# A change to a kernel

A Trainium2 kernel in Tile. Each change is traced through the code before it is run; then its result is given, and at the end why.

## The inputs

From the reference program:

~~~python
D_MODEL = 2048
BATCH = 1
SEQ = 512
DEPTH = 1
D_SSM = D_MODEL
SSM_HEAD_DIM = 64
N_SSM_HEADS = D_SSM // SSM_HEAD_DIM
SSM_GROUPS = 4
D_STATE = 128
CONV_WIDTH = 4
CONV_PAD = (2, 1)
CHUNK = 128
D_XBC = D_SSM + 2 * SSM_GROUPS * D_STATE
N_ATTN_HEADS = D_MODEL // 128
QK_NOPE_DIM = 128
QK_ROPE_DIM = 64
V_HEAD_DIM = 128
D_ATTN = N_ATTN_HEADS * V_HEAD_DIM
Q_LORA = 3 * D_MODEL // 8
KV_LORA = D_MODEL // 4
Q_BLOCK = 128
ROPE_THETA = 10000.0
EPS = 1e-6
D_IN = D_SSM + D_XBC + 2 * N_SSM_HEADS + Q_LORA + KV_LORA + QK_ROPE_DIM + D_ATTN + 2 * D_MODEL
kernel_name = "bidir_hybrid_ssd_mla_gated_merge"
_drawn_inputs = setup_inputs
def setup_inputs(seed: int = 0) -> dict:
    key = jax.random.key(seed)
    ks = jax.random.split(key, 24)
    f32 = jnp.float32
    def nrm(k, shape, fan_in):
        return jax.random.normal(k, shape, f32) * (fan_in ** -0.5)
    def gain(k, shape):
        return 1.0 + 0.02 * jax.random.normal(k, shape, f32)
    def a_log(k):
        return jnp.log(jax.random.uniform(k, (DEPTH, N_SSM_HEADS), f32, minval=1.0, maxval=16.0))
    def dt_bias(k):
        lo, hi = math.log(0.001), math.log(0.1)
        dt = jnp.exp(jax.random.uniform(k, (DEPTH, N_SSM_HEADS), f32) * (hi - lo) + lo)
        return dt + jnp.log(-jnp.expm1(-dt))
    x = jax.random.normal(ks[0], (BATCH, SEQ, D_MODEL), f32)
    offsets = jax.random.randint(ks[1], (BATCH, 1), 0, 4096, dtype=jnp.int32)
    positions = (jnp.arange(SEQ, dtype=jnp.int32)[None, :] + offsets).astype(jnp.int32)
    return {
        "x": x,
        "positions": positions,
        "norm_w": gain(ks[2], (DEPTH, D_MODEL)),
        "w_in": nrm(ks[3], (DEPTH, D_MODEL, D_IN), D_MODEL),
        "conv_w": nrm(ks[4], (DEPTH, CONV_WIDTH, D_XBC), CONV_WIDTH),
        "conv_b": 0.02 * jax.random.normal(ks[5], (DEPTH, D_XBC), f32),
        "a_log_fwd": a_log(ks[6]),
        "a_log_bwd": a_log(ks[7]),
        "dt_bias_fwd": dt_bias(ks[8]),
        "dt_bias_bwd": dt_bias(ks[9]),
        "d_skip": gain(ks[10], (DEPTH, N_SSM_HEADS)),
        "ssm_norm_w": gain(ks[11], (DEPTH, D_SSM)),
        "q_norm_w": gain(ks[12], (DEPTH, Q_LORA)),
        "w_uq": nrm(ks[13], (DEPTH, Q_LORA, N_ATTN_HEADS * (QK_NOPE_DIM + QK_ROPE_DIM)), Q_LORA),
        "kv_norm_w": gain(ks[14], (DEPTH, KV_LORA)),
        "w_ukv": nrm(ks[15], (DEPTH, KV_LORA, N_ATTN_HEADS * (QK_NOPE_DIM + V_HEAD_DIM)), KV_LORA),
        "w_proj_ssm": nrm(ks[16], (DEPTH, D_SSM, D_MODEL), D_SSM),
        "w_proj_attn": nrm(ks[17], (DEPTH, D_ATTN, D_MODEL), D_ATTN),
        "w_out": nrm(ks[18], (DEPTH, D_MODEL, D_MODEL), D_MODEL),
        "final_norm_w": gain(ks[19], (D_MODEL,)),
    }
def setup_inputs(seed=0):
    import zlib
    import numpy as np
    out = dict(_drawn_inputs(seed))
    spreads = {}
    factors = {'norm_w': 3.88,
     'conv_b': 29.896,
     'd_skip': 64.0,
     'ssm_norm_w': 49.088,
     'q_norm_w': 8.0,
     'w_uq': 2.819,
     'kv_norm_w': 8.0,
     'final_norm_w': 8.487}
    for name, (base, spread) in spreads.items():
        noise = np.random.default_rng([zlib.crc32(name.encode()), seed]).standard_normal(out[name].shape)
        drawn = base * np.exp(spread * noise) if base else spread * noise
        out[name] = __import__('jax').numpy.asarray(drawn.astype(out[name].dtype))
    for name, factor in factors.items():
        out[name] = (out[name] * factor).astype(out[name].dtype)
    return out
~~~

## The kernel

This version passes the check below. Parts that the changes do not touch are left out, as marked.

~~~python
import math
from collections import deque
import numpy as np
import concourse.bacc as bacc
import concourse.bass as bass
import concourse.tile as tile
from concourse import mybir
from concourse.bass_utils import run_bass_kernel_spmd
F32 = mybir.dt.float32
F32R = mybir.dt.float32r
I32 = mybir.dt.int32
AF = mybir.ActivationFunctionType
ALU = mybir.AluOpType
AX = mybir.AxisListType
P = 128
D = 2048
SEQ = 512
# ... lines 18 to 28 left out
C_SSM, C_XBC, C_DT, C_QA, C_KVA, C_KR, C_ZA, C_GS, C_GA = 0, 2048, 5120, 5184, 5952, 6464, 6528, 8576, 10624
# ... lines 30 to 34 left out
V_NORM, V_CW, V_CB, V_SN, V_QN, V_KN, V_DTB, V_ALOG = 0, 16, 112, 136, 152, 158, 162, 163
# ... lines 36 to 39 left out
def _split_const(v, bits):
    parts, rest = [], v
    for b in bits:
# ... lines 43 to 45 left out
        parts.append(part)
        rest -= part
    parts.append(float(np.float32(rest)))
    return parts
PI_PARTS = _split_const(TWO_PI, (11, 11))
MAGIC = 1.5 * 2.0 ** 23
AHEAD = 60
LOAD_AHEAD = 160
def build(tc, a):
# ... lines 55 to 57 left out
    def open_pool(name, bufs=1, side="left", **kw):
# ... lines 59 to 62 left out
    def close_pool(name):
        opened.pop(name).__exit__(None, None, None)
    manual = tc.manual_schedule(engines={mybir.EngineType.PE})
    manual.__enter__()
    cm_ps = tc.tile_pool(name="ps", bufs=1, space=bass.MemoryType.PSUM)
    ps = cm_ps.__enter__()
# ... lines 69 to 73 left out
    gp = open_pool("gp")
    wp = open_pool("wp")
# ... lines 76 to 85 left out
    xbc_d = [[scratch(f"xbc_d{g}_{i}") for i in range(6)] for g in range(GROUPS)]
    qkv_d = [scratch(f"qkv_d{i}") for i in range(10)]
    rq_d, rkv_d = scratch("rq_d"), scratch("rkv_d")
    zs_d, gs_d, ga_d, ms_d = ([[scratch(f"{n}{t}_{b}") for b in range(4)] for t in range(TT)]
# ... lines 90 to 92 left out
    h_d = {w: scratch(f"h_{w}", 2048) for w in ("x21", "S3")}
    OPS = ("x11", "x12", "x21", "x22", "S1", "S2", "S3", "S4")
    yn_d, o_d = ({w: scratch(f"{n}_{w}", 2048) for w in OPS} for n in ("yn", "o"))
# ... lines 96 to 105 left out
    def mm(n="mm"):
        return ps.tile([P, SEQ], F32, tag="mm", bufs=3, name=n)
    def pa(n="pa"):
        return ps.tile([P, SEQ], F32, tag="pa", bufs=2, name=n)
    def pb(n="pb"):
        return ps.tile([P, SEQ], F32, tag="pb", bufs=2, name=n)
    def pc(n="pc"):
        return ps.tile([P, SEQ], F32, tag="pc", bufs=1, name=n)
    ahead = [0]
    def wchunk(src, n):
        with tc.high_priority(offset=ahead[0]):
            raw = wp.tile([P, 1024], F32, tag="wraw", bufs=3, name="wraw")[:, :n]
            nc.sync.dma_start(raw, src)
            h = wp.tile([P, 1024], F32R, tag="wh", bufs=3, name="wh")[:, :n]
            l = wp.tile([P, 1024], F32R, tag="wl", bufs=3, name="wl")[:, :n]
            act.copy(h, raw)
            (dve if ahead[0] else pool).tensor_sub(l, raw, h.bitcast(F32))
        return h, l
    def mm3(out, wh, wl, xh, xl, start, stop):
        pe.matmul(out, wh, xh, start=start, stop=False)
        pe.matmul(out, wh, xl, start=False, stop=False)
        pe.matmul(out, wl, xh, start=False, stop=stop)
    def gemm(out, chunks, xh, xl):
        total = sum(c[2] for c in chunks)
        for src, k0, nk in chunks:
            h, l = wchunk(src, nk * P)
            for k in range(nk):
                mm3(out, h[:, k * P:(k + 1) * P], l[:, k * P:(k + 1) * P],
                    xh[:, k0 + k, :], xl[:, k0 + k, :], k0 + k == 0, k0 + k == total - 1)
# ... lines 135 to 153 left out
    for t in range(TT):
# ... lines 155 to 165 left out
        for i in range(2):
            cs = slice(i * D // 2, (i + 1) * D // 2)
            if t >= TT - 2 and i == 1:
                act.activation(xt[:, cs], xt[:, cs], AF.Copy, scale=r)
            else:
                dve.tensor_scalar_mul(xt[:, cs], xt[:, cs], r)
        xs_t.append(xt)
    tps = [mm(), mm(), mm(), pa(), pa(), pb(), pb(), pc()]
    def x_turn(k, t):
        pe.transpose(tps[k % 8][:, t * P:(t + 1) * P], xs_t[t][:, k * P:(k + 1) * P], ident)
    def x_out(k):
        nw = vec[:, V_NORM + k:V_NORM + k + 1]
        act.activation(h_h[:, k, :], tps[k % 8], AF.Copy, scale=nw)
# ... lines 179 to 185 left out
    for k in range(8):
        tps[k] = (mm, mm, mm, pa, pa, pb, pb, pc)[k]()
# ... lines 188 to 193 left out
    def in_gemm(tile_i, n="mm"):
        return gemm(mm(n), win(tile_i), h_h, h_l)
# ... lines 196 to 203 left out
    for _ in range(5):
# ... lines 205 to 208 left out
    ahead[0] = AHEAD
# ... lines 210 to 214 left out
    def dt_make(new):
# ... lines 216 to 220 left out
        tc.keep_in_program_order(act.activation(an, vec[0:64, V_ALOG:V_ALOG + 1], AF.Exp))
# ... lines 222 to 239 left out
    def dt_turn():
        tp = pb()
# ... lines 242 to 246 left out
    def dt_sums():
        sm = pa()
# ... lines 249 to 252 left out
        tot = pb()
# ... lines 254 to 257 left out
    def r_sum(sq, n, new):
        rp = pc("rp")
        pe.matmul(rp, ones, sq, start=True, stop=True)
        vv = new("vv")
        dve.tensor_scalar(vv, rp, 1.0 / n, EPS, ALU.mult, ALU.add)
        return small_rsqrt(vv, SEQ, new)
    class Fill:
        def __init__(self):
            self.q = deque()
            self.done = set()
        def add(self, key, gen):
            self.q.append((key, gen))
        def step(self):
            key, gen = self.q[0]
            try:
                return next(gen)
            except StopIteration:
                self.q.popleft()
# ... lines 276 to 283 stand in the diff
        def all(self):
            while self.q:
                self.step()
    def run(gen):
        for _ in gen:
            pass
    def gemm_steps(out, chunks, xh, xl):
        total = sum(c[2] for c in chunks)
        for src, k0, nk in chunks:
            h, l = wchunk(src, nk * P)
            for k in range(nk):
                mm3(out, h[:, k * P:(k + 1) * P], l[:, k * P:(k + 1) * P],
                    xh[:, k0 + k, :], xl[:, k0 + k, :], k0 + k == 0, k0 + k == total - 1)
                yield 3
    fill = Fill()
    def st(name):
        return gp.tile([P, SEQ], F32, tag="st", bufs=3, name=name)
    def conv_silu(pst, ch, o, new):
        w = lambda k: vec[:, V_CW + ch * CW + k:V_CW + ch * CW + k + 1]
        acc = new("cacc")
        act.activation(acc, pst, AF.Identity, bias=vec[:, V_CB + ch:V_CB + ch + 1], scale=w(2))
# ... lines 305 to 309 left out
    def xbc_gen(g, i, new):
        p_ = mm("xbc")
        yield from gemm_steps(p_, win(T_XBC + 6 * g + i), h_h, h_l)
        put(xbc_d[g][i], conv_silu(p_, (4 * g + i, 16 + g, 20 + g)[max(0, i - 3)], st("xbc"), new))
    def za_gen(i):
        p_ = mm("za")
        yield from gemm_steps(p_, win(T_ZA + i), h_h, h_l)
        g_ = st("za")
        act.activation(g_, p_, AF.Silu)
        put(za_d[i], g_)
    def qkv_gen(i, sq, new):
        p_ = mm("qkv")
        yield from gemm_steps(p_, win(T_QKV + i), h_h, h_l)
        g_ = st("qkv")
# ... lines 324 to 331 left out
    def split_into(hi_, lo_, raw, sign=1):
        if sign == 1:
            act.copy(hi_, raw)
            dve.tensor_sub(lo_, raw, hi_.bitcast(F32))
        else:
            act.activation(hi_, raw, AF.Copy, scale=-1.0)
            dve.scalar_tensor_tensor(lo_, raw, -1.0, hi_.bitcast(F32), ALU.mult, ALU.subtract)
    def view4(t):
        return t.rearrange("p (k t) -> p k t", k=4)
    def raw_load(src, q):
        t = wp.tile([P, 1024], F32, tag="wraw", bufs=3, name="xraw")
        nc.sync.dma_start(t, src[:, q * 1024:(q + 1) * 1024])
        return t
    class Ops:
        def __init__(self, src):
            self.src, self.raws, self.view = src, {}, {}
        def load(self, which):
            self.raws[which] = [raw_load(self.src[which], q) for q in range(2)]
        def split(self, which, op):
            for q, t in enumerate(self.raws.pop(which)):
                ks = slice(4 * q, 4 * q + 4)
                split_into(op[:, 0, ks], op[:, 1, ks], view4(t), -1 if which == "S2" else 1)
            self.view[which] = lambda s, j, i: op[:, s, j, i * P:(i + 1) * P]
    def w_load(t, w, cp, kh, cb, m):
        with tc.high_priority(offset=LOAD_AHEAD):
            nc.sync.dma_start(t, a[w][cp, kh, cb, m])
        return t
    def w_more(t, w, cp, kh, cb, m, ahead_=AHEAD):
        with tc.high_priority(offset=ahead_):
            pool.dma_start(t, a[w][cp, kh, cb, m], accum_op=ALU.add)
    def w_split(raw):
        with tc.high_priority(offset=AHEAD):
            h = wp.tile([P, 1024], F32R, tag="wh", bufs=3, name="wh")
            l = wp.tile([P, 1024], F32R, tag="wl", bufs=3, name="wl")
            split_into(h, l, raw)
        return h, l
    def w_tile(tag):
        with tc.high_priority(offset=LOAD_AHEAD):
            if tag == "w":
                return wp.tile([P, 1024], F32, tag="wraw", bufs=3, name="wraw")
            return cols.tile([P, 1024], F32, tag=tag, bufs=4, name=tag)
    def sum_tile(tag):
        if tag == "kk" or tag == "u" and kk:
            return kk.tile([P, SEQ], F32, tag="kk", bufs=2, name=tag)
        return part_.tile([P, SEQ], F32, tag=tag, bufs=2, name=tag)
    def evict(banks, tag):
        out = []
        with tc.high_priority(offset=AHEAD):
            for b in banks:
                out.append(sum_tile(tag))
                act.copy(out[-1], b)
        return out
    later = deque()
    def after(n, f):
        later.append([n, f])
    def product_done():
        for e in later:
# ... lines 389 to 401 stand in the diff
            if extra:
                extra(m, raw)
            if pre and m == 2:
                pre()
            for i in range(2):
                for jj in range(2):
                    j = 2 * m + jj
                    xh, xl = op(0, j, i), op(1, j, i)
                    wh, wl = (t[:, jj * 512:(jj + 1) * 512] for t in (h, l))
                    pe.matmul(bs[i], xh, wh, start=(j == 0), stop=False)
# ... lines 412 to 419 stand in the diff
        def __init__(self, w, ops, r, done, fetch=None, hooks=None):
            self.w, self.ops, self.r, self.done = w, ops, r, done
            self.fetch, self.hooks = fetch or (lambda t, b: None), hooks or {}
        def hook(self, cp, name):
            for f in self.hooks.get((cp, name), ()):
                f()
        def op(self, which):
            return self.ops.view[which]
        def pre(self, t0, b):
            return lambda: [self.fetch(t0 + i, b) for i in range(2)]
        def minus_r(self, out, x, y):
            (dve.tensor_sub if self.r == 1 else dve.tensor_add)(out, x, y)
        def r_sum(self, out, x, y):
            if self.r == 1:
                dve.tensor_add(out, x, y)
            else:
                dve.scalar_tensor_tensor(out, x, -1.0, y, ALU.mult, ALU.subtract)
        def first(self, cp, name):
            return product(name, self.op("x11"), lambda m: w_load(w_tile("w"), self.w, cp, 0, 0, m))
        def second(self, cp, p1, out, extra=None, name="P2"):
            C = yield from product(name, self.op("x12"), lambda m: w_load(w_tile("w"), self.w, cp, 1, 0, m), extra,
                                   self.pre(0, 2 * cp))
            for i in range(2):
                o = out(i)
                (dve.tensor_add if self.r == 1 else dve.tensor_sub)(o, p1[i], C[i])
                self.done(i, 2 * cp, o)
        def head(self):
            a = evict((yield from self.first(0, "P1")), "p1")
# ... lines 448 to 469 stand in the diff
                with tc.high_priority(offset=AHEAD):
                    dve.tensor_add(raw, raw, Y[m])
# ... lines 472 to 494 stand in the diff
            A = yield from product("P7", self.op("S3"), lambda m: Y[m], None, self.pre(2, 2 * cp + 1))
            for i in range(2):
                self.minus_r(p5[i], p5[i], A[i])
                self.done(2 + i, 2 * cp + 1, p5[i])
                dve.tensor_add(u[i], u[i], A[i])
            self.hook(cp, "P7")
            A = yield from product("P4", self.op("x22"), lambda m: X[m], None, self.pre(2, 2 * cp))
            for i in range(2):
                self.r_sum(u[i], u[i], A[i])
                self.done(2 + i, 2 * cp, u[i])
            self.hook(cp, "P4")
    h_ops = Ops(h_d)
# ... lines 507 to 509 left out
    s_op = {w: so.tile([P, 2, 8, 256], F32R, name=w) for w in ("S1", "S2", "S4")}
    def h_sums(q):
# ... lines 512 to 520 left out
        x21, x22 = whole("x21", 1, 0), whole("x22", 1, 1)
        put(h_d["x21"][:, cs], x21)
        dve.tensor_sub(x22, x21, x22)
        keep("S1", x22)
        x11 = whole("x11", 0, 0)
        s3 = sxq("s3")
        dve.tensor_sub(s3, x11, x21)
        put(h_d["S3"][:, cs], s3)
        dve.tensor_sub(x11, x22, x11)
        keep("S2", x11)
        x12 = whole("x12", 0, 1)
        dve.tensor_add(x12, x12, x11)
        keep("S4", x12)
    for i in range(6):
        run(xbc_gen(0, (4, 5, 0, 1, 2, 3)[i], sxt))
        if i in (1, 3):
            h_sums(i // 2)
    dt_make(sxd)
    close_pool("sx")
    def h_part(which, t0, q):
# ... lines 541 to 549 stand in the diff
        h_ops.view[w] = lambda s, j, i, k0=k0, t0=t0: (h_h, h_l)[s][:, k0 + j, t0 + i * P:t0 + (i + 1) * P]
    wx = open_pool("wx", reuse_waits="tile")
    cols = part_ = wx
    for tag, n, w in (("X", 4, 1024), ("p1", 2, SEQ), ("p5", 2, SEQ), ("u", 2, SEQ), ("pad", 2, SEQ), ("Y", 4, 1024)):
        for _ in range(n):
            wx.tile([P, w], F32, tag=tag, bufs=n, name=f"{tag}_place")
    kk = None
    def gate(f, dst):
        def done(t, b, o):
            act.activation(o, o, f)
            put(dst[t][b], o)
        return done
    def h_back():
        h_ops.raws["x21"] = []
        for q in range(2):
            t = w_tile("Y")
            nc.sync.dma_start(t, h_d["x21"][:, q * 1024:(q + 1) * 1024])
# ... lines 567 to 572 stand in the diff
            run(p_.pair(cp))
    close_pool("wx")
    close_pool("so")
    sp = open_pool("sp", reuse_waits="tile")
    scn = sp.tile([P, 2 * SEQ], F32, name="scn")
    act.dma_start(scn, a["scn"])
    scan_f, scan_b = scn[:, :SEQ], scn[:, SEQ:]
    dsk = sp.tile([P, P], F32, name="dsk")[:, :NH]
# ... lines 581 to 603 left out
    def add_fill(kind, n):
        for _ in range(n):
            if kind == "za":
                fill.add("za", za_gen(za_left.pop(0)))
            else:
                i = qkv_left.pop(0)
                fill.add("qkv", qkv_gen(i, sq_q if i < 6 else sq_kv, tmp2))
    def rsqrt1(v):
        return small_rsqrt(v, 1, lambda n: hi.tile([P, 1], F32, tag={"rt": "mx", "rr": "nm"}[n], bufs=4, name=n))
    def y_norm(c, g, y):
        z = st("z")
        nc.sync.dma_start(z, zs_d[c][g])
        dve.tensor_mul(y, y, z)
# ... lines 617 to 623 stand in the diff
            pe.transpose(tp[:, i * P:(i + 1) * P], y[:, i * P:(i + 1) * P], ident)
        for i in range(4):
            k = 4 * g + i
            act.activation(y[:, i * P:(i + 1) * P], tp[:, i * P:(i + 1) * P], AF.Copy,
                           scale=vec[:, V_SN + k:V_SN + k + 1] if g < 2 else vneg[:, k - 8:k - 7])
        d = yn_d[f"x{c // 2 + 1}{g // 2 + 1}"].rearrange("p (k t) -> p k t", k=8)
        put(d[:, 4 * (g % 2):4 * (g % 2) + 4, c % 2 * P:(c % 2 + 1) * P], y.rearrange("p (k t) -> p k t", k=4))
    turns = deque()
    def ssd_group(g):
# ... lines 633 to 641 left out
        def transposed(src):
            tp = pb()
# ... lines 644 to 651 left out
            def f():
                tp = transposed(xs)
                act.copy(xT[:, :, ct * P:(ct + 1) * P], tp.rearrange("p (c k) -> p c k", c=TT))
            return f
        if g:
            fill.until(("xbc", g))
        nc.sync.dma_start(BT, xbc_d[g][4])
        nc.sync.dma_start(CT, xbc_d[g][5])
        xss = []
        for ct in range(4):
            xss.append(tmp2("xs"))
            nc.sync.dma_start(xss[ct], xbc_d[g][ct])
        act.copy(c_h, CT)
        pool.tensor_sub(c_l, CT, c_h.bitcast(F32))
        if g + 1 < GROUPS:
            for i in range(6):
# ... lines 668 to 679 stand in the diff
            dt_sums()
        post_b()
        for ct in range(4):
            post_x(ct, xss[ct])()
        gap()
        yo = sw.tile([P, TT, SEQ], F32, tag="yo", name="yo")
        yoh = yo.rearrange("p c (h k) -> p c h k", h=HPG)
        S = [None, None]
# ... lines 688 to 695 left out
        def state(dd, c, xw):
            loc = pa("loc")
            mm3(loc, b_h[:, c, :], b_l[:, c, :], xw[0], xw[1], True, True)
            if S[dd] is None:
                S[dd] = sw.tile([P, HPG, 64], F32, tag=f"S{dd}", name=f"S{dd}")
                dve.tensor_copy(flat(S[dd]), loc)
            else:
                s_ = S[dd]
                dve.tensor_mul(s_, s_, bc_heads(dec[:, c, dd * NH + g * HPG:dd * NH + (g + 1) * HPG], 64))
                dve.tensor_add(flat(s_), flat(s_), loc)
# ... lines 706 to 710 left out
        def offdiag(dd, c, s_):
            off = pa("off")
            cs = slice(c * P, (c + 1) * P)
            mm3(off, c_h[:, cs], c_l[:, cs], s_[0], s_[1], True, True)
# ... lines 715 to 720 left out
        for i in range(3):
# ... lines 722 to 725 left out
            if turns:
                y_turn(*turns.popleft())
# ... lines 728 to 731 left out
        def cb_make(c):
            cs = slice(c * P, (c + 1) * P)
            cb = pb("cb")
# ... lines 735 to 740 left out
        def seg_make(c, q):
            h0 = g * HPG + q * 4
            sums = []
            for dd, mask in ((0, scan_f), (1, scan_b)):
# ... lines 745 to 747 left out
                sums.append(tmp2("sum"))
# ... lines 749 to 761 left out
        def diag(c, q, G):
            if q == 0:
                ybs[c] = pc("yb")
# ... lines 765 to 768 left out
            if q == 1:
# ... lines 770 to 772 left out
                turns.append((c, g, y))
        last = None
        for c in range(TT):
            cb_make(c)
            for q in range(2):
                G = seg_make(c, q)
                gap()
                if q == 0 and turns:
                    y_turn(*turns.popleft())
# ... lines 782 to 786 left out
        y_turn(*turns.popleft())
        diag(*last)
        if g == 2:
            put(rkv_d, r_sum(sq_kv, KL, tmp2))
        if g == 1:
            put(rq_d, r_sum(sq_q, QL, tmp2))
# ... lines 793 to 795 left out
    fill.run(60)
    y_turn(*turns.popleft())
# ... lines 798 to 810 left out
    def compressed(i0, n, r_d, vcol, xh, xl):
        R = aw.tile([P, SEQ], F32, tag="R", bufs=2, name="R")
        nc.sync.dma_start(R, r_d)
        for i in range(n):
            raw = aw.tile([P, SEQ], F32, tag="raw", bufs=6, name="raw")
            nc.sync.dma_start(raw, qkv_d[i0 + i])
            w = vec[:, vcol + i:vcol + i + 1]
            dve.scalar_tensor_tensor(raw, raw, w, R, ALU.mult, ALU.mult)
# ... lines 819 to 825 stand in the diff
    dve.tensor_copy(ang, posi)
    dve.tensor_scalar_mul(ang, ang, cst[:, K_INV:K_INV + 1])
    dve.tensor_scalar(nn, ang, 1.0 / TWO_PI, MAGIC, ALU.mult, ALU.add)
    dve.tensor_scalar(nn, nn, -MAGIC, None, ALU.add)
    dve.tensor_scalar(nh_, nn, 2.0 ** -11, MAGIC, ALU.mult, ALU.add)
    dve.tensor_scalar(nh_, nh_, -MAGIC, 2.0 ** 11, ALU.add, ALU.mult)
    dve.tensor_sub(nl_, nn, nh_)
    c1, c2, c3 = PI_PARTS
    for q_, c_ in ((nh_, c1), (nl_, c1), (nh_, c2), (nl_, c2), (nn, c3)):
        dve.scalar_tensor_tensor(ang, q_, -c_, ang, ALU.mult, ALU.add)
    def wrap(t):
        dve.tensor_scalar(nn, t, math.pi, -TWO_PI, ALU.is_gt, ALU.mult)
        dve.tensor_add(t, t, nn)
        dve.tensor_scalar(nn, t, -math.pi, TWO_PI, ALU.is_lt, ALU.mult)
# ... lines 840 to 850 stand in the diff
        act.dma_start(k2[qd * 32:(qd + 1) * 32, :], kr_d[32:64, :])
    dve.tensor_mul(o1, k1, cosT)
    dve.tensor_mul(kt, k2, sinT)
    dve.tensor_sub(o1, o1, kt)
    dve.tensor_mul(o2, k2, cosT)
    dve.tensor_mul(kt, k1, sinT)
    dve.tensor_add(o2, o2, kt)
    for qd in range(4):
        r_ = slice(qd * 32, (qd + 1) * 32)
        act.copy(kra[r_, :], (o1, o2)[qd % 2][r_, :])
    pool.memset(krb.bitcast(F32), 0.0)
    for qd in range(2):
        r_ = slice(qd * 32, (qd + 1) * 32)
        dve.tensor_sub(krb[r_, :], (o1, o2)[qd][r_, :], kra[r_, :].bitcast(F32))
    fill.all()
    ahead[0] = AHEAD
    close_pool("aw")
    close_pool("hp")
    at = open_pool("at", side="right", reuse_waits="tile")
    qrs, vs, qks = {}, {}, {}
    def at_t(name):
        return at.tile([P, SEQ], F32, tag="t", bufs=8, name=name)
    def rope_gen(hg):
        t1 = mm("t1")
        yield from gemm_steps(t1, [(a["wur"][hg, 0], 0, 6)], cq_h, cq_l)
# ... lines 876 to 878 left out
        yield None
        t2 = mm("t2")
        yield from gemm_steps(t2, [(a["wur"][hg, 1], 0, 6)], cq_h, cq_l)
        q2, qa = at_t("q2"), at_t("qa")
        dve.tensor_mul(qa, t2, sinT)
        dve.tensor_mul(q2, t2, cosT)
# ... lines 885 to 887 left out
        for j, s_ in enumerate((q1, q2)):
            act.copy(qr[:, j, :], s_)
            dve.tensor_sub(qr[:, 2 + j, :], s_, qr[:, j, :].bitcast(F32))
        qrs[hg] = qr
        yield None
    def v_gen(hg):
# ... lines 894 to 896 left out
        for i in range(2):
            wh, wl = wchunk(a["wv"][hg, i], 1024)
            for t2 in range(2):
                vp = mm("vp")
                for t in (2 * t2, 2 * t2 + 1):
                    o = vp[:, (t % 2) * 256:(t % 2 + 1) * 256]
                    tk = slice(t * P, (t + 1) * P)
                    for k in range(4):
                        s_ = slice(k * 256, (k + 1) * 256)
                        pe.matmul(o, ckv_h[:, k, tk], wh[:, s_], start=(k == 0), stop=False)
                        pe.matmul(o, ckv_h[:, k, tk], wl[:, s_], start=False, stop=False)
                        pe.matmul(o, ckv_l[:, k, tk], wh[:, s_], start=False, stop=(k == 3))
                        yield 1.5
                vv = vp.rearrange("p (t c) -> p t c", t=2)
                sl = (slice(None), slice(2 * t2, 2 * t2 + 2), slice(i * 256, (i + 1) * 256))
                act.copy(v_h[sl], vv)
                dve.tensor_sub(v_l[sl], vv, v_h[sl].bitcast(F32))
            yield None
    def qk_gen(hd):
        qp = mm("qp")
        yield from gemm_steps(qp, [(a["wun"][hd], 0, 6)], cq_h, cq_l)
# ... lines 918 to 920 left out
        kp = mm("kp")
        yield from gemm_steps(kp, [(a["wk"][hd], 0, 4)], ckv_h, ckv_l)
# ... lines 923 to 932 left out
    def chain(*gens):
        for g_ in gens:
            yield from g_
    def part(gen):
        for n in gen:
            if n is None:
                return
            yield n
    rv = chain(rope_gen(0), v_gen(0))
    for i in range(4):
        fill.add("rv", part(rv))
    fill.add(("qk", 0), qk_gen(0))
    for hd in range(1, AH):
        fill.add(("qk", hd), qk_gen(hd))
        if hd % 4 == 1 and hd < 12:
            rv = chain(rope_gen(hd // 4 + 1), v_gen(hd // 4 + 1))
        if hd < 12 and hd % 4:
            for _ in range(2 if hd % 4 == 3 else 1):
                fill.add(("rv", hd), part(rv))
    fill.until(("qk", 0))
    fill.run(15)
    heads = {}
    def scores(hd, t):
        qh, ql, kh, kl, stack, zt = qks[hd]
        tk = slice(t * P, (t + 1) * P)
        s = pa("s")
# ... lines 959 to 964 left out
        dve.tensor_reduce(mx, s, AX.X, ALU.max)
        dve.tensor_scalar_mul(nm, mx, -SCALE)
        pr = at_t("pr")
        act.activation(pr, s, AF.Exp, bias=nm, scale=SCALE, accum_out=sm_)
# ... lines 969 to 971 left out
    def trans(hd, t):
        tk = slice(t * P, (t + 1) * P)
        pt_h, pt_l, prs = heads[hd]
        tp = pb()
# ... lines 976 to 980 left out
    def pv(hd, bank=pc):
        pt_h, pt_l, _ = heads.pop(hd)
        v_h, v_l = vs[hd // 4]
        zt = qks.pop(hd)[5]
# ... lines 985 to 995 left out
    def sums(src, cs):
        def cp(d, s_):
            return lambda: pool.dma_start(src[d][:, cs], src[s_][:, cs])
        def add(d, s_):
            return lambda: pool.dma_start(src[d][:, cs], src[s_][:, cs], accum_op=ALU.add, max_dma_last_dim=2048)
        return [(cp("S3", "x11"), cp("S1", "x21")), (add("S3", "x21"), add("S1", "x22")), (cp("S2", "S3"),),
                (add("S2", "x22"),), (cp("S4", "S2"),), (add("S4", "x12"),)]
    for step in sums(yn_d, slice(0, 2048)):
        for f in step:
            f()
    xa = xb = None
    def slot(which):
        op_pool, tag, n = (xa, "opa", 2) if which in ("x11", "x12") else (xb, "opb", 5)
        return op_pool.tile([P, 2, 8, 256], F32R, tag=tag, bufs=n, name=f"{which}_")
    y_ops, o_ops = Ops(yn_d), Ops(o_d)
    def L(ops, w):
        return lambda: ops.load(w)
# ... lines 1013 to 1020 stand in the diff
        nc.sync.dma_start(fetched[t, b], ga_d[t][b])
        fetched["m", t, b] = sum_tile("ms")
        nc.sync.dma_start(fetched["m", t, b], ms_d[t][b])
    def done_ps(t, b, o):
        dve.tensor_mul(o, o, fetched.pop((t, b)))
        nc.sync.dma_start(ms_d[t][b], o)
    def done_pa(t, b, o):
        dve.tensor_mul(o, o, fetched.pop((t, b)))
        dve.tensor_add(o, o, fetched.pop(("m", t, b)))
        def turn():
# ... lines 1031 to 1033 left out
            if b < 2:
                o_ = st("turned")
# ... lines 1036 to 1041 left out
        after(1, turn)
    m_raw, mg = {}, {}
    def m_load(b):
        return lambda: m_raw.update({b: [raw_load(m_d[b], q) for q in range(2)]})
    def m_split(b):
        def f():
            t = mg[b] = xb.tile([P, 2, 4, SEQ], F32R, tag="opb", bufs=5, name="m")
            for q, r_ in enumerate(m_raw.pop(b)):
                split_into(t[:, 0, 2 * q:2 * q + 2], t[:, 1, 2 * q:2 * q + 2], r_.rearrange("p (k t) -> p k t", k=2))
# ... lines 1051 to 1057 stand in the diff
        for i in range(2):
            tt = 2 * len(big) + i
            act.dma_start(t[:, i], a["x"][tt * P:(tt + 1) * P, :])
        big.append(t)
# ... lines 1062 to 1073 stand in the diff
        (1, "P3"): [m_split(0), m_load(1)], (1, "P7"): [m_split(1)]})
    for hd in range(AH):
        pt_h = at.tile([P, TT, SEQ], F32R, tag="pt_h", bufs=2, name="pt_h")
        pt_l = at.tile([P, TT, SEQ], F32R, tag="pt_l", bufs=2, name="pt_l")
        heads[hd] = (pt_h, pt_l, {})
        fill.until(("qk", hd))
        unit = 3 if hd < 12 else 2 if hd < AH - 1 else 7
        early = unit if hd < AH - 1 else 0
        scores(hd, 0)
        if hd:
            fill.run(early)
            trans(hd - 1, 3)
        fill.run(2 * early)
        scores(hd, 1)
        fill.run(3 * early)
        if hd:
            pv(hd - 1)
        if hd == 12:
            for step in sums(o_d, slice(0, 1024)):
                for f in step:
# ... lines 1094 to 1096 left out
        fill.run(3 * unit)
        trans(hd, 1)
        fill.run(2 * unit)
        scores(hd, 3)
        fill.run(3 * unit)
        trans(hd, 2)
        fill.run(3 * unit)
        if hd == AH - 2:
            fill.all()
            close_pool("ap")
            xa = part_ = open_pool("xa", reuse_waits="tile")
            for w in ("x11", "x12"):
                y_ops.load(w)
                y_ops.split(w, slot(w))
            kk = kp_
            fill.add("head", wps.head())
    fill.run(12)
    trans(AH - 1, 3)
    fill.run(24)
# ... lines 1116 to 1128 stand in the diff
    for cg in range(4):
        fw.append(xa.tile([P, SEQ], F32, tag=("p1", "p5")[cg // 2], bufs=2, name=f"fw{cg}"))
        act.dma_start(fw[cg], a["fnw"][:, cg * SEQ:(cg + 1) * SEQ].broadcast_to([P, SEQ]))
    ssf = few(16).rearrange("p (t b) -> p t b", t=TT)
    last_w = {}
    def xo(t, cg):
        return big[t // 2][:, t % 2, cg * SEQ:(cg + 1) * SEQ]
    def out_chunk(acc, t, kc, h, l, start, stop):
        tk = slice(t * P, (t + 1) * P)
        for k in range(2):
            kk_ = kc * 2 + k
            mh, ml = (mg[kk_ // 4][:, s_, kk_ % 4, tk] for s_ in range(2))
# ... lines 1141 to 1144 left out
    def w_out(cg, kc):
        return w_split(w_load(w_tile("w"), "wo", cg // 2, kc // 4, cg % 2, kc % 4))
    def out_add(cg, t, acc):
        o = xo(t, cg)
        dve.tensor_add(o, o, acc)
        scr = st("scr")
# ... lines 1151 to 1153 left out
    def last_load(i):
        raw = w_load(w_tile("w"), "wo", 1, i // 4, 1, i % 4)
        if i < 2:
            if i == 0:
                last_w["op"] = xb.tile([P, 2, 2, 1024], F32R, tag="opb", bufs=5, name="keep")
            h, l = (last_w["op"][:, i, s_] for s_ in range(2))
        else:
            h, l = (xb.tile([P, 1024], F32R, tag=tag, bufs=4, name="keep") for tag in "XY")
        split_into(h, l, raw)
        last_w[i] = (h, l)
    ORDER = (0, 1, 2, 3, 6, 7, 4, 5)
    for cg in range(3):
        accs = [pa("f"), pa("f"), pb("f"), pb("f")] if cg == 1 else [mm("f"), mm("f"), mm("f"), pc("f")]
        for n, kc in enumerate(ORDER):
            h, l = w_out(cg, kc)
# ... lines 1169 to 1175 stand in the diff
        for t in range(TT):
            out_add(cg, t, accs[t])
    def finish(t):
        v = few(1)
        dve.tensor_reduce(v, ssf[:, t, :], AX.X, ALU.add)
        dve.tensor_scalar(v, v, 1.0 / D, EPS, ALU.mult, ALU.add)
        r = rsqrt1(v)
        for cg in (3, 0, 1, 2):
# ... lines 1184 to 1188 left out
            else:
                act.activation(o, o, AF.Copy, scale=r)
# ... lines 1191 to 1193 left out
    for t, acc in enumerate([pa("f"), pa("f"), pb("f"), pb("f")]):
# ... lines 1195 to 1199 left out
    close_pool("xb")
    close_pool("xa")
    close_pool("kp_")
    close_pool("wp")
# ... lines 1204 to 1208 left out
def layout(inp):
    c = np.ascontiguousarray
    w = inp["w_in"][0]
    cols = [np.arange(C_DT, C_DT + 64), np.arange(C_KR, C_KR + 64)]
    for g in range(GROUPS):
        cols.append(np.arange(C_XBC + g * 512, C_XBC + (g + 1) * 512))
        cols.append(np.arange(C_XBC + D + g * P, C_XBC + D + (g + 1) * P))
        cols.append(np.arange(C_XBC + D + 512 + g * P, C_XBC + D + 512 + (g + 1) * P))
    cols.append(np.arange(C_QA, C_QA + QL))
    cols.append(np.arange(C_KVA, C_KVA + KL))
    cols.append(np.arange(C_ZA, C_ZA + D))
    wi = c(w[:, np.concatenate(cols)].reshape(2, 8, P, N_TILES, P).transpose(3, 0, 2, 1, 4))
# ... lines 1221 to 1240 left out
        np.eye(P, dtype=f), np.ones((P, P), f), (i[:, None] <= i).astype(f), (i[:, None] >= i).astype(f),
# ... lines 1242 to 1244 left out
    return {
# ... lines 1246 to 1248 left out
        "wps": blocks(inp["w_proj_ssm"][0]), "wpa": blocks(inp["w_proj_attn"][0]), "wo": blocks(inp["w_out"][0]),
# ... lines 1250 to 1261 left out
~~~

## The check

Each version is built for the chip and then run in the instruction-level simulator with its race detector on. The run must end, and the outputs must be finite and agree with the reference within bounds. A version can fail by a data race, a semaphore race, a deadlock, NaN or inf, wrong values, a read of memory that it has not written, or a refusal by the build. The simulator fills memory that was never written with NaN and refuses most reads of bytes that still belong to an earlier tile. Tile gives a tile its slot at its first write; tiles of one tag take their slots in the order in which the code first writes them, while other ready work may be reordered; a deadlock over slots is found when the kernel is built.

## Change 1, to the kernel above

~~~diff
--- before.py
+++ after.py
@@ -276,8 +276,10 @@
                 self.done.add(key)
                 return 0
         def run(self, n):
-            while n > 0 and self.q:
-                n -= self.step()
+            got = 0
+            while n > got and self.q:
+                got += self.step()
+            return got
         def until(self, key):
             while key not in self.done:
                 self.step()
@@ -389,13 +391,14 @@
             e[0] -= 1
         while later and later[0][0] <= 0:
             later.popleft()[1]()
-    SETS = {"P1": (mm, mm), "P5": (pb, pb), "P6": (pa, pa), "P2": (mm, pc), "P3": (mm, mm), "P7": (pb, pb),
-            "P4": (mm, pc), "P1b": (pa, pa), "P2b": (mm, mm)}
-    before_ = deque(["P1", "P1"])
+    SETS = ((mm, mm), (mm, pc), (pa, pa), (pb, pb))
+    used = deque([0, 0, 3])
     def turn_bank(i):
-        return SETS[before_[0]][i]("turn")
+        return SETS[used[1]][i]("turn")
     def product(name, op, chunk, extra=None, pre=None):
-        bs = [b(name) for b in SETS[name]]
+        used.append((used[-1] + 1) % 4)
+        used.popleft()
+        bs = [b(name) for b in SETS[used[-1]]]
         for m in range(4):
             raw = chunk(m)
             h, l = w_split(raw)
@@ -412,8 +415,6 @@
                     pe.matmul(bs[i], xh, wl, start=False, stop=False)
                     pe.matmul(bs[i], xl, wh, start=False, stop=(j == 7))
             yield 12
-        before_.append(name)
-        before_.popleft()
         product_done()
         return bs
     class Strassen:
@@ -448,22 +449,63 @@
             yield from self.second(0, a, lambda i: sum_tile("p5"))
             b = evict((yield from self.first(1, "P1b")), "kk")
             self.p1 = (a, b)
-            yield from self.second(1, b, lambda i: sum_tile("p5"), None, "P2b")
-        def pair(self, cp, headed=False):
+        def head_end(self):
+            return self.second(1, self.p1[1], lambda i: sum_tile("ms"), None, "P2b")
+        def late(self, cp, between=None):
+            w, p1, X, Y = self.w, self.p1[cp], [], []
+            def c3(m):
+                Y.append(w_load(w_tile("Y"), w, cp, 1, 1, m))
+                X.append(w_load(w_tile("X"), w, cp, 0, 0, m))
+                return Y[m]
+            def t2(m, raw):
+                with tc.high_priority(offset=AHEAD):
+                    dve.tensor_add(X[m], X[m], raw)
+                Y[m] = w_load(w_tile("Y"), w, cp, 0, 0, m)
+                w_more(Y[m], w, cp, 0, 1, m)
+            def t4(m, raw):
+                r_ = w_load(w_tile("w"), w, cp, 1, 0, m)
+                with tc.high_priority(offset=AHEAD):
+                    dve.tensor_add(X[m], X[m], r_)
+            b3 = evict((yield from product("P3", self.op("S4"), c3, lambda m, raw: w_more(raw, w, cp, 0, 1, m))), "p5")
+            self.hook(cp, "P3")
+            if between:
+                yield from between()
+                self.hook(cp, "P2b")
+            b7 = evict((yield from product("P7", self.op("S3"), lambda m: Y[m], t2)), "ms")
+            self.hook(cp, "P7")
+            A = yield from product("P6", self.op("S2"), lambda m: X[m], t4, self.pre(2, 2 * cp))
+            for i in range(2):
+                dve.tensor_add(p1[i], p1[i], A[i])
+                dve.tensor_add(b7[i], b7[i], p1[i])
+                self.minus_r(b3[i], b3[i], p1[i])
+            self.hook(cp, "P6")
+            A = yield from product("P4", self.op("x22"), lambda m: X[m])
+            for i in range(2):
+                self.r_sum(p1[i], b7[i], A[i])
+                self.done(2 + i, 2 * cp, p1[i])
+            self.hook(cp, "P4")
+            def both():
+                self.pre(0, 2 * cp + 1)()
+                room = wp.tile([P, 1024], F32, tag="wraw", bufs=3, name="gates")
+                for i in range(2):
+                    self.fetch(2 + i, 2 * cp + 1, room[:, i * SEQ:(i + 1) * SEQ])
+            A = yield from product("P5", self.op("S1"), lambda m: Y[m], None, both)
+            for i in range(2):
+                self.r_sum(b3[i], b3[i], A[i])
+                self.done(i, 2 * cp + 1, b3[i])
+            for i in range(2):
+                self.minus_r(b7[i], A[i], b7[i])
+                self.done(2 + i, 2 * cp + 1, b7[i])
+            self.hook(cp, "P5")
+        def pair(self, cp):
             w = self.w
             X, Y = [], []
-            if not headed:
-                def c1(m):
-                    X.append(w_load(w_tile("X"), w, cp, 0, 0, m))
-                    return X[m]
-                p1 = evict((yield from product("P1", self.op("x11"), c1, lambda m, raw: w_more(raw, w, cp, 0, 1, m))), "p1")
-                self.hook(cp, "P1")
-            else:
-                p1 = self.p1[cp]
+            def c1(m):
+                X.append(w_load(w_tile("X"), w, cp, 0, 0, m))
+                return X[m]
+            p1 = evict((yield from product("P1", self.op("x11"), c1, lambda m, raw: w_more(raw, w, cp, 0, 1, m))), "p1")
+            self.hook(cp, "P1")
             def c5(m):
-                if headed:
-                    X.append(w_load(w_tile("X"), w, cp, 0, 0, m))
-                    w_more(X[m], w, cp, 0, 1, m, LOAD_AHEAD)
                 Y.append(w_load(w_tile("Y"), w, cp, 1, 1, m))
                 return X[m]
             def t2(m, raw):
@@ -472,23 +514,20 @@
             def t4(m, raw):
                 with tc.high_priority(offset=AHEAD):
                     dve.tensor_add(X[m], X[m], raw)
-            def t4_alone(m, raw):
-                t4(m, w_load(w_tile("w"), w, cp, 1, 0, m))
             p5 = evict((yield from product("P5", self.op("S1"), c5, t2)), "p5")
             self.hook(cp, "P5")
-            A = yield from product("P6", self.op("S2"), lambda m: X[m], t4_alone if headed else None)
-            u = p1 if headed else [sum_tile("u") for _ in range(2)]
+            A = yield from product("P6", self.op("S2"), lambda m: X[m])
+            u = [sum_tile("u") for _ in range(2)]
             for i in range(2):
                 dve.tensor_add(u[i], p1[i], A[i])
                 self.minus_r(p5[i], p5[i], u[i])
             self.hook(cp, "P6")
-            if not headed:
-                yield from self.second(cp, p1, lambda i: p1[i], t4)
-                self.hook(cp, "P2")
+            yield from self.second(cp, p1, lambda i: p1[i], t4)
+            self.hook(cp, "P2")
             B = yield from product("P3", self.op("S4"), lambda m: Y[m], lambda m, raw: w_more(raw, w, cp, 0, 1, m),
                                    self.pre(0, 2 * cp + 1))
             for i in range(2):
-                o = sum_tile("ms" if headed else "p1")
+                o = sum_tile("p1")
                 self.r_sum(o, p5[i], B[i])
                 self.done(i, 2 * cp + 1, o)
             self.hook(cp, "P3")
@@ -541,9 +580,6 @@
         t = h_ops.raws[which][q]
         h, l = part_of(1, 0, q)
         split_into(h, l, view4(t))
-    h_ops.load("S3")
-    for q in range(2):
-        h_part("S3", 256, q)
     for w in s_op:
         h_ops.view[w] = lambda s, j, i, w=w: s_op[w][:, s, j, i * P:(i + 1) * P]
     for w, k0, t0 in (("x11", 0, 0), ("x12", 8, 0), ("x22", 8, 256), ("S3", 0, 256)):
@@ -567,6 +603,8 @@
             h_ops.raws["x21"].append(t)
     gates = [Strassen(*g_) for g_ in (("wz", h_ops, 1, gate(AF.Silu, zs_d)), ("wgs", h_ops, 1, gate(AF.Sigmoid, gs_d)),
                                       ("wga", h_ops, 1, gate(AF.Sigmoid, ga_d)))]
+    gates[0].hooks = {(0, "P1"): [lambda: h_ops.load("S3")],
+                      (0, "P5"): [lambda: [h_part("S3", 256, q) for q in range(2)]]}
     gates[2].hooks = {(1, "P7"): [h_back, lambda: [h_part("x21", 256, q) for q in range(2)]]}
     for p_ in gates:
         for cp in range(2):
@@ -617,7 +655,7 @@
         s_ = ssz[:, 4 * c + g:4 * c + g + 1]
         act.activation(z, y, AF.Square, accum_out=s_)
         dve.tensor_scalar(s_, s_, 1.0 / 512, EPS, ALU.mult, ALU.add)
-        dve.tensor_scalar_mul(y, y, rsqrt1(s_))
+        act.activation(y, y, AF.Copy, scale=rsqrt1(s_))
     def y_turn(c, g, y):
         tp = pb("turn")
         for i in range(4):
@@ -668,12 +706,12 @@
                 fill.add(("xbc", g + 1) if i == 5 else "xbc", xbc_gen(g + 1, i, tmp2))
         for kind, n in ((("qkv", 4),), (("qkv", 4),), (("qkv", 2), ("za", 1)), (("za", 10),))[g]:
             add_fill(kind, n)
-        left = [(10 * 48, 10 * 48, 9 * 48, 10 * 48)[g], 18]
+        total = (10 * 48, 10 * 48, 9 * 48, 10 * 48)[g]
+        shares = [0.7] * 2 + [0.8] * 6 + [1.25] * 10
+        left = [0, total * 1.0 / sum(shares)]
         def gap():
-            n = left[0] // left[1]
-            left[0] -= n
-            left[1] -= 1
-            fill.run(n)
+            left[0] += shares.pop(0) * left[1]
+            left[0] -= fill.run(left[0])
         gap()
         if g == 0:
             dt_turn()
@@ -819,7 +857,9 @@
             act.copy(xh[:, i, :], raw)
             dve.tensor_sub(xl[:, i, :], raw, xh[:, i, :].bitcast(F32))
     compressed(0, 6, rq_d, V_QN, cq_h, cq_l)
+    fill.run(48)
     compressed(6, 4, rkv_d, V_KN, ckv_h, ckv_l)
+    fill.run(36)
     posi = aw.tile([P, SEQ], I32, tag="a", bufs=6, name="posi")
     act.dma_start(posi, a["pos"].broadcast_to([P, SEQ]))
     ang, ang2, nn, nh_, nl_ = (aw.tile([P, SEQ], F32, tag="a", bufs=6, name=n) for n in ("ang", "ang2", "nn", "nh_", "nl_"))
@@ -840,11 +880,13 @@
         dve.tensor_add(t, t, nn)
         lim = float(np.nextafter(np.float32(math.pi), np.float32(0)))
         dve.tensor_scalar(t, t, lim, -lim, ALU.min, ALU.max)
+    fill.run(36)
     dve.tensor_scalar(ang2, ang, math.pi / 2, None, ALU.add)
     wrap(ang)
     act.activation(sinT, ang, AF.Sin)
     wrap(ang2)
     act.activation(cosT, ang2, AF.Sin)
+    fill.run(48)
     k1, k2, o1, o2, kt = (aw.tile([P, SEQ], F32, tag="a", bufs=6, name=n) for n in ("k1", "k2", "o1", "o2", "kt"))
     for qd in range(4):
         act.dma_start(k1[qd * 32:(qd + 1) * 32, :], kr_d[0:32, :])
@@ -1013,8 +1055,8 @@
     def C(ops, w):
         return lambda: ops.split(w, slot(w))
     fetched = {}
-    def fetch_ps(t, b):
-        fetched[t, b] = st("gate")
+    def fetch_ps(t, b, room=None):
+        fetched[t, b] = st("gate") if room is None else room
         nc.sync.dma_start(fetched[t, b], gs_d[t][b])
     def fetch_pa(t, b):
         fetched[t, b] = st("gate")
@@ -1051,7 +1093,7 @@
         return f
     o_half = sums(o_d, slice(1024, 2048))
     def o_sums(n):
-        return lambda: [f() for f in o_half[n]]
+        return lambda: [tc.keep_in_program_order(f()) for f in o_half[n]]
     big = []
     def residual():
         t = xa.tile([P, 2, D], F32, tag="opa", bufs=2, name="big")
@@ -1062,12 +1104,12 @@
     def m_room(b):
         mg[b] = xb.tile([P, 2, 4, SEQ], F32R, tag="opb", bufs=5, name="m")
     wps = Strassen("wps", y_ops, -1, done_ps, fetch_ps, {
-        (0, "P5"): [C(y_ops, "S4"), L(y_ops, "S3"), o_sums(0)], (0, "P6"): [C(y_ops, "S3"), L(y_ops, "x22"), o_sums(1)],
-        (0, "P3"): [C(y_ops, "x22"), L(o_ops, "x11"), o_sums(2)],
-        (0, "P7"): [C(o_ops, "x11"), L(o_ops, "x12"), o_sums(3)], (0, "P4"): [C(o_ops, "x12"), o_sums(4)],
-        (1, "P5"): [L(o_ops, "S1"), o_sums(5)], (1, "P6"): [C(o_ops, "S1"), L(o_ops, "S2")],
-        (1, "P3"): [C(o_ops, "S2"), L(o_ops, "S4")], (1, "P7"): [C(o_ops, "S4"), L(o_ops, "S3")],
-        (1, "P4"): [C(o_ops, "S3"), L(o_ops, "x22")]})
+        (0, "P3"): [C(y_ops, "S3"), L(y_ops, "S2"), C(y_ops, "S2")], (0, "P2b"): [L(y_ops, "x22"), C(y_ops, "x22")],
+        (0, "P7"): [L(y_ops, "S1"), C(y_ops, "S1"), o_sums(0)], (0, "P6"): [L(o_ops, "x11"), o_sums(1)],
+        (0, "P4"): [C(o_ops, "x11"), L(o_ops, "x12"), o_sums(2)], (0, "P5"): [C(o_ops, "x12"), o_sums(3)],
+        (1, "P3"): [L(o_ops, "S1"), o_sums(4)], (1, "P7"): [C(o_ops, "S1"), L(o_ops, "S2"), o_sums(5)],
+        (1, "P6"): [C(o_ops, "S2"), L(o_ops, "S4")], (1, "P4"): [C(o_ops, "S4"), L(o_ops, "S3")],
+        (1, "P5"): [C(o_ops, "S3"), L(o_ops, "x22")]})
     wpa = Strassen("wpa", o_ops, -1, done_pa, fetch_pa, {
         (0, "P1"): [C(o_ops, "x22")],
         (1, "P1"): [residual], (1, "P6"): [lambda: m_room(2), lambda: m_room(3)], (1, "P2"): [residual, m_load(0)],
@@ -1116,13 +1158,15 @@
     pv(AH - 1, pb)
     close_pool("at")
     xb = cols = open_pool("xb", side="right", reuse_waits="tile")
-    for w in ("S1", "S2"):
-        y_ops.load(w)
-        y_ops.split(w, slot(w))
-    L(y_ops, "S4")()
+    xb.tile([P, 2, 8, 256], F32R, tag="opb", bufs=5, name="place")
+    for w in ("S4", "S3"):
+        y_ops.raws[w] = [cols.tile([P, 1024], F32, tag="X", bufs=4, name="xraw") for q in range(2)]
+        for q in range(2):
+            nc.sync.dma_start(y_ops.raws[w][q], yn_d[w][:, q * 1024:(q + 1) * 1024])
+    C(y_ops, "S4")()
     fill.all()
-    run(wps.pair(0, True))
-    run(wps.pair(1, True))
+    run(wps.late(0, wps.head_end))
+    run(wps.late(1))
     run(wpa.pair(0))
     run(wpa.pair(1))
     fw = []
@@ -1169,7 +1213,6 @@
             for t in range(TT):
                 out_chunk(accs[t], t, kc, h, l, n == 0, n == 7)
             if cg == 0 and n == 1:
-                before_[0] = "P5"
                 product_done()
             if cg == 2 and n < 6:
                 last_load(n)
~~~

### Trace

1. The hunks, in order.
   - `Fill.run` counts up into `got` and returns it.
   - `SETS` becomes four bank pairs, and `used` replaces `before_`. Every `product` takes the next pair of PSUM tags mm, pa, pb, pc.
   - The old `before_` update after the loop goes.
   - `head` loses its last product. `head_end` and `late` are new; `pair` loses its `headed` form. Tags p1, p5, ms, kk, X, Y and wraw are touched.
   - The S3 load and split move from before the gates into hooks of `gates[0]`.
   - `y_norm` scales on ACT.
   - `gap` follows a list of shares.
   - Four `fill.run` calls are added around the rope setup.
   - `fetch_ps` takes an optional `room`.
   - `o_sums` wraps its DMAs.
   - The `wps` hooks are rewritten for the new product order.
   - The tail loads S4 and S3 through X tiles and runs `late`.
   - `before_[0] = "P5"` goes.

2. `Fill.run`. For n = 21 and steps of 12, the old form goes 21, 9, -3: two steps. The new form goes 0, 12, 24: also two. Each step makes the same progress, and the returned value is used only in `gap`. This closes on `while n > got and self.q`.

3. `gap`. The shares number 2 + 6 + 10 = 18, the same as the old divisor 18. The calls per group are one at the start, one after `post_x` and others in left-out lines, so `shares.pop(0)` can be counted only against the old `left[1]`. The old code divided by `left[1]`, which would be zero at a 19th call, so at most 18 calls exist and the pop cannot run dry. Overshoot carries over as a negative `left[0]`.

4. Bank rotation during the gates. `used = deque([0, 0, 3])`, and each product does `used.append((used[-1] + 1) % 4)`. The first product takes set 0 (mm, mm), the second set 1 (mm, pc), the third set 2 (pa, pa), the fourth set 3 (pb, pb), the fifth set 0 again. One `pair` has P1, P5, P6, P2, P3, P7, P4: seven products. `for p_ in gates` with `for cp in range(2)` gives 3 × 2 × 7 = 42. Product number n (from 0) takes set n mod 4, so the last gate product, number 41, takes set 1. Within the gates PE runs only products, so each set is drained before its next turn; sets 0 and 1 together ask for three mm and one pc, which equals the bufs. Nothing fails there.

5. Which sets does the head get? No other printed line calls `product` before `fill.add("head", wps.head())`, and `used` is a new name, so no unchanged left-out line can reset it. The head's products are numbers 42, 43 and 44:
   - P1: set 2, (pa, pa).
   - P2: set 3, (pb, pb).
   - P1b: set 0, (mm, mm).

   Before the change these were (mm, mm), (mm, pc) and (pa, pa), and P2 stayed off pb.

6. Where do those products fall in PE's program order? The head enters `fill` at the end of `hd == AH - 2`, after `fill.all()`, so the queue holds only the head. For hd = 15, `unit` is 7 and `early` is 0. The runs of `early` do nothing. Lines 1094 to 1096 are left out; they must hold the body of `for f in step:`, and `trans(hd, 0)` and `scores(hd, 2)` are printed nowhere else, which fills three lines. Each product step yields 12 per m. The PE order from there is:
   - `fill.run(3 * unit)`, 21: P1 m = 0 and 1, into pa and pa.
   - `trans(15, 1)`: a pb bank.
   - `fill.run(2 * unit)`, 14: P1 m = 2 and 3.
   - `scores(15, 3)`: a pa bank.
   - `fill.run(3 * unit)`, 21: the evict of P1, then P2 m = 0 and 1.
   - `trans(15, 2)`: a pb bank.
   - `fill.run(3 * unit)`, 21: P2 m = 2 and 3.

7. Does `scores(15, 3)` block? P1 holds both pa banks, and its evict is written after `scores`. But all P1 matmuls precede `scores` on PE, and the evict's `act.copy` is on ACT, which `manual_schedule` does not list. The copies need only P1's results and two p1 tiles, so they can run and free the banks. This one closes.

8. Does `trans(15, 2)` block? P2's m = 0 pass starts both banks with `pe.matmul(bs[i], xh, wh, start=(j == 0), stop=False)` for i = 0 and 1, so both pb tiles have their slots. The tag is `tag="pb", bufs=2`. `trans` opens with `tp = pb()` and must write that tile from PE, which needs a third pb slot. The P2 tiles are released only after their last accessors: the matmuls of m = 2 and 3, then `dve.tensor_add`/`tensor_sub` in `second` on `C[i]`. Those matmuls come after `trans(15, 2)` in program order, and `tc.manual_schedule(engines={mybir.EngineType.PE})` holds PE to the written order.

   So the transpose waits for a pb bank, the bank waits for the P2 matmuls, and those wait behind the transpose on the same engine. Earlier pb tiles do not help: both slots belong to P2.

9. Could a different left-out line 1095 or 1096 shift the phase? Another `fill.run` there would need one of `trans(hd, 0)` or `scores(hd, 2)` to be absent, yet `pv` consumes all four query blocks. The phase rests on this reading of two unseen lines. A shift by two steps would put P2 m = 0 and 1 before `scores(15, 3)` and complete P2 before `trans(15, 2)`, so the reading matters, but the count of lines supports it.

10. Remaining places, briefly. In `late`, X starts as W00; the Y of c3 gains W01 in place through `w_more`, and X gains the `t2`/`t4` additions, in a Winograd order; p1 is the evicted P1 (tags p1 and kk), b3 takes p5, b7 takes ms after `head_end` has stored its ms outputs. The Y tile of each m is requested again in `t2` only after the split of the first has read it, with four slots per tag. `fetch(2 + i, 2 * cp + 1, room[...])` passes a third argument, which only `fetch_ps` accepts, and only `wps` runs `late`.

11. `act.activation(y, y, AF.Copy, scale=rsqrt1(s_))` takes a `[P, 1]` scale on ACT, the same form as `scale=r` above. The Trainium skill's ScalarE page lists scale as an immediate or per-partition pointer, so the operand is legal. The S3 hooks load at P1 and split at P5, ahead of P7, the first reader of S3, and `h_part("x21", 256, q)`, behind `h_back`, replaces those columns only after the last P7.

12. `o_sums` order: steps 0 to 5 sit on six successive hooks, and `C(o_ops, "x11")` or `L(o_ops, "S1")` follow as the old list had them. No fault is found there. The forecast rests on step 8: at the last attention head P2 of the head product owns both pb banks, while a transpose between its halves in PE's fixed order needs a third. The cycle does not depend on timing and is a slot cycle, expected to be found at the build, ahead of any numeric result. The residual doubt is the two unseen lines of step 9.

Verdict before the run: it deadlocks (chance of passing: 9 in 100).

### Result

The version deadlocked.

~~~text
DeadlockException: Deadlock detected!
Tile gate_13237 (needed by I-13238, InstDMACopy from kernel.py::1060) is waiting for a slot of tag 'st' of pool 'gp' (bufs=3); all of that tag's slots are held by gate_12925, gate_12927, gate_13235.
Tile pb_12912 (needed by I-12913, InstMatmult from kernel.py::1019) is waiting for a slot of tag 'pb' (without tag= or offset=, a tile's tag is its name) of pool 'ps' (bufs=2); all of that tag's slots are held by P2_12874, P2_12875.
Tile wh_12996 (needed by I-12998, InstTensorCopy from kernel.py::336) is waiting for a slot of tag 'wh' (without tag= or offset=, a tile's tag is its name) of pool 'wp' (bufs=3); all of that tag's slots are held by wh_12921, wh_12943, wh_12971.
Tile xraw_13182 (needed by I-13183, InstDMACopy from kernel.py::345) is waiting for a slot of tag 'wraw' of pool 'wp' (bufs=3); all of that tag's slots are held by wraw_12994, wraw_13012, wraw_13065.
If the tiles on a line above must be live at the same time, raise bufs= for their tag or give some of them another tag.
  line 1301, in kernel: with tile.TileContext(nc) as tc:
~~~

## Trying a fix

Step 8 found this: the message's `pb_12912` waits for the two `pb` slots that `P2_12874` and `P2_12875` hold. The line is `used = deque([0, 0, 3])`. A repair that changes only the seed must put head P2 off pb and pa; its seed also gives the last `turn` pa instead of mm.

~~~diff
--- before.py
+++ after.py
@@ -393,5 +393,5 @@
             later.popleft()[1]()
     SETS = ((mm, mm), (mm, pc), (pa, pa), (pb, pb))
-    used = deque([0, 0, 3])
+    used = deque([0, 0, 1])
     def turn_bank(i):
         return SETS[used[1]][i]("turn")
~~~

Gate products are 0 to 41, so the head's P1, P2 and P1b now take (mm, mm), (mm, pc), (pa, pa), as before the change. Product 68 gets (pa, pa), so the turn inside the first output column group avoids the three mm and one pc that `accs` hold. The risk is an SBUF slot fault or a race in the reordered tail that the deadlock hid; recounting wraw, st and opb found none, so passing is likely. Chance of passing: 82 in 100.

The patched version passed the check.

The run confirms that the new seed ends the deadlock; the patched version was not run on a chip. It cures the fault and keeps the rotation, the deferred products and all the other hunks, undoing none; it only shifts which banks the products and the turns take. P2 on pa would not block by itself, since `scores(15, 3)` comes before P2 starts. The rotation would then put P1b on (pb, pb), though, and `trans(15, 3)` takes a pb bank between P1b's m = 0 and its m = 3. That the old seed would also block the last turn on mm is likely, but the lines of `turn` that take its bank are left out, and no run tested it alone.

## Why change 1 failed

A tag with two slots cannot serve a product that holds both and a transpose that PE's fixed order places between that product's halves; the slots free only after the later half. The rule comes from the message and from `manual_schedule`. Before the change the table entry `"P2": (mm, pc)` kept the head's second product off the transposes' tag, whatever had run before. The rotation keeps it off only by its phase, so the seed has to suit the count of products made earlier.

On a chip. The build stops while the instructions are being ordered, so no program exists and nothing reaches a chip.

The trace in hindsight. Step 8 decided it, on the phase found in step 5 and the interleaving in step 6. Steps 6 and 9 rested on three left-out lines. The message supports their reading, and no line of it waits for a `pa` slot, so `scores(15, 3)` did not block, as step 7 said.

The trace did not follow the rotation past the head: it notes in step 1 that `before_[0] = "P5"` goes, but does not count which set the turn in the first output column group then gets.

Step 3 is false in placing every call of `gap` but two in left-out lines: the printed loop over `c` and `q` calls it eight times per group. The bound of 18 calls still holds.

Step 12 is false in "follow as the old list had them". `L(o_ops, "S1")` moved from beside `o_sums(5)` to beside `o_sums(4)`, and `C(o_ops, "x11")` from beside `o_sums(3)` to beside `o_sums(2)`. The order still holds there, because S1 is complete after `o_sums(1)`.

To carry over. When a fixed bank table per product becomes a running rotation, count the products made before each place where other code on an engine kept in program order takes banks of the same tags, and check that no product holds all of a tag's slots across such a use.
